# A change to a kernel

A Trainium2 kernel in Tile. Each change is traced through the code before it is run; then its result is given, and at the end why.

## The inputs

From the reference program:

~~~python
D_MODEL = 1024
BATCH = 1
SEQ = 256
DEPTH = 2
CHUNK = 64
N_MIXERS = 3
ALPHA = (2.0 * DEPTH) ** 0.25
BETA = (8.0 * DEPTH) ** -0.25
LN_EPS = 1e-5
RMS_EPS = 1e-6
SC_WIDTH = 3
MLA_HEADS = 8
QK_NOPE = 128
QK_ROPE = 64
V_HEAD = 128
Q_LORA = 3 * D_MODEL // 8
KV_LORA = D_MODEL // 4
ROPE_THETA = 10000.0
Q_BLOCK = 128
CONF_WIDTH = 31
D_FF = 4 * D_MODEL
N_A = len(range(0, DEPTH, N_MIXERS))
N_B = len(range(1, DEPTH, N_MIXERS))
N_C = len(range(2, DEPTH, N_MIXERS))
DEPTH_2 = 1
LEFT_CHUNKS = 8
BAND = LEFT_CHUNKS + 1
EPS = 1e-5
D_FF_2 = 2816
SSD_HEADS = 16
SSD_HEAD_DIM = 64
SSD_INNER = SSD_HEADS * SSD_HEAD_DIM
SSD_GROUPS = 2
SSD_STATE = 128
CONV_WIDTH = 4
CONV_DIM = SSD_INNER + 2 * SSD_GROUPS * SSD_STATE
ATT_HEADS = 8
ATT_HEAD_DIM = 64
ATT_INNER = ATT_HEADS * ATT_HEAD_DIM
MAX_REL = 256
MIX_WIDTH = SSD_INNER + ATT_INNER
PROJ_DIM = SSD_INNER + CONV_DIM + SSD_HEADS + 3 * ATT_INNER
_drawn_inputs = setup_inputs
def setup_inputs(seed=0):
    out = dict(first_inputs(seed))
    for name, value in second_inputs(seed + 1).items():
        if name != "x":
            out[name + "_2"] = value
    return out
def setup_inputs(seed=0):
    import zlib
    import numpy as np
    out = dict(_drawn_inputs(seed))
    spreads = {}
    factors = {'mla_g_q': 8.0,
     'mla_g_kv': 8.0,
     'ffn1_norm_2': 5.394,
     'mix_norm_2': 2.936,
     'conv_b_2': 15.315,
     'ssd_norm_2': 27.529,
     'rel_bias_2': 26.563,
     'ffn2_norm_2': 23.028,
     'final_norm_2': 22.773,
     'd_skip_2': 46.108}
    for name, (base, spread) in spreads.items():
        noise = np.random.default_rng([zlib.crc32(name.encode()), seed]).standard_normal(out[name].shape)
        drawn = base * np.exp(spread * noise) if base else spread * noise
        out[name] = __import__('jax').numpy.asarray(drawn.astype(out[name].dtype))
    for name, factor in factors.items():
        out[name] = (out[name] * factor).astype(out[name].dtype)
    return out
~~~

## The kernel

This version passes the check below. Parts that the changes do not touch are left out, as marked.

~~~python
from contextlib import ExitStack, nullcontext
import concourse.bass as bass
import concourse.tile as tile
from concourse import mybir
from concourse._compat import with_exitstack
from concourse.masks import make_identity
F32 = mybir.dt.float32
F32R = mybir.dt.float32r
BF16 = mybir.dt.bfloat16
AF = mybir.ActivationFunctionType
ALU = mybir.AluOpType
AX = mybir.AxisListType
ENG = mybir.EngineType
P = 128
D = 1024
S = 256
ALPHA = 4.0 ** 0.25
LN_EPS = 1e-5
MLA_EPS = 1e-6
RMS_EPS = 1e-5
D_FF = 4096
D_FF_2 = 2816
# ... lines 23 to 29 stand in the diff
W_BUFS = 11
WORK_BUFS = 36
BC_BUFS = 3
ALL = ("sc", "mlp0", "mla", "mlp1", "ffn1", "hyb", "ffn2")
def bank_heads(hh, b):
    return list(range(b, 8, 2)) if hh == 0 else [4 * (b // 2) + b % 2 + i for i in (0, 2)]
class Feat:
    def __init__(self, core, n):
        self.n = n
        m = (n + 1) // 2
        self.h = [core.work(F32R, "fh") for _ in range(m)]
        self.l = [core.work(F32R, "fl") for _ in range(m)]
    def full(self, k):
        s = slice((k % 2) * S, (k % 2) * S + S)
        return self.h[k // 2][:, s], self.l[k // 2][:, s]
    def half(self, k, hh):
        a = (k % 2) * S + hh * P
        return self.h[k // 2][:, a:a + P], self.l[k // 2][:, a:a + P]
    def pair(self, t, hh):
        s = slice(hh * P, hh * P + P)
        return (self.h[t].rearrange("p (c s) -> p c s", c=2)[:, :, s],
                self.l[t].rearrange("p (c s) -> p c s", c=2)[:, :, s])
class Wide:
    def __init__(self, core, n):
        self.n = n
        self.t = [core.work(F32R, "fx") for _ in range(n)]
# ... lines 56 to 59 left out
    def half(self, k, hh):
        a = hh * P
        return self.t[k][:, a:a + P], self.t[k][:, S + a:S + a + P]
class Core:
    def __init__(self, ctx, tc, t, out, phases):
# ... lines 65 to 68 left out
        self.const = pool("const", 1)
# ... lines 70 to 74 left out
        self.smallp = pool("small", 28)
        self.psp = pool("ps", 8, space=bass.MemoryType.PSUM)
        self.ident = self.const.tile([P, P], F32, tag="ident", name="ident")
        make_identity(nc, self.ident)
        self.nhalf = self.const.tile([P, 1], F32, tag="nhalf", name="nhalf")
        nc.vector.memset(self.nhalf, -0.5)
        self.x = [self.const.tile([P, D], F32, tag=f"x{i}", name=f"x{i}") for i in range(2)]
# ... lines 82 to 86 left out
        self.xT = None
        self.trq = []
        self.normq = []
    def work(self, dt=F32, name="wk"):
        return self.workp.tile([P, 512], dt, tag="work", name=name)
    def ps(self, name="ps"):
        return self.psp.tile([P, 512], F32, tag="ps", name=name)
    def small(self, n=16, name="sm", dt=F32):
        return self.smallp.tile([P, 32], dt, tag="small", name=name)[:, :n]
    def bc(self, src, n=D, name="bc"):
        t = self.bcp.tile([P, D], F32, tag="bc", name=name)
        self.nc.sync.dma_start(out=t[:, :n], in_=src.partition_broadcast(P))
# ... lines 99 to 107 left out
    def dma_ahead(self):
        while self.n_dma < len(self.plan) and self.n_dma < self.n_split + RAW_BUFS:
            src, nk, nn = self.plan[self.n_dma][:3]
            r = self.rawp.tile([P, SUB], F32, tag="raw", name="raw")
            if len(self.plan[self.n_dma]) > 3:
                self.nc.sync.dma_start(out=r.rearrange("p (b k n) -> p b k n", b=2, k=nk), in_=src)
            else:
                self.nc.sync.dma_start(out=r[:, :nk * nn].rearrange("p (k n) -> p k n", k=nk), in_=src)
            self.raw[self.n_dma] = r
            self.n_dma += 1
    def pump(self, n=99):
        nc = self.nc
        self.dma_ahead()
        while n > 0 and self.n_split < len(self.plan) and self.n_split < self.n_rel + W_BUFS:
            i = self.n_split
            _, nk, nn = self.plan[i][:3]
# ... lines 124 to 127 left out
            with self.tc.issue_after(self.gate[i]) if i in self.gate else nullcontext():
                nc.scalar.copy(h[:, :m], r[:, :m])
            nc.vector.tensor_tensor(out=l[:, :m], in0=r[:, :m], in1=h[:, :m].bitcast(F32), op=ALU.subtract)
# ... lines 131 to 149 left out
    def wcol(self, ps, xT, ws, c0):
        mm = self.nc.tensor.matmul
        parts = [(w[0][:, k, c0:c0 + P], w[1][:, k, c0:c0 + P]) for w in ws for k in range(w[0].shape[1])]
        for k, w in enumerate(parts):
            x = xT.full(k)
            mm(ps, lhsT=w[0], rhs=x[0], start=k == 0, stop=False)
            mm(ps, lhsT=w[0], rhs=x[1], start=False, stop=False)
        for k, w in enumerate(parts):
            mm(ps, lhsT=w[1], rhs=xT.full(k)[0], start=False, stop=k == len(parts) - 1)
    def wblock(self, ps, xT, ws, c0=0):
        for c in range(2):
            self.wcol(ps[:, c * S:(c + 1) * S], xT, ws, c0 + c * P)
    def wide(self, out, ws, c0):
        mm = self.nc.tensor.matmul
        xT, ps = self.xT, self.ps("wd")
        parts = [(w[0][:, k, c0:c0 + P], w[1][:, k, c0:c0 + P]) for w in ws for k in range(w[0].shape[1])]
        for k, w in enumerate(parts):
            mm(ps, lhsT=w[0], rhs=xT.both(k), start=k == 0, stop=False)
        for k, w in enumerate(parts):
            mm(ps[:, :S], lhsT=w[1], rhs=xT.full(k)[0], start=False, stop=k == len(parts) - 1)
        self.nc.scalar.copy(out, ps[:, S:])
        self.nc.vector.tensor_tensor(out=out, in0=ps[:, :S], in1=out, op=ALU.add)
# ... lines 172 to 176 left out
    def xblock(self, ps, xT, hh, ws):
        parts = [(w[0][:, k], w[1][:, k]) for w in ws for k in range(w[0].shape[1])]
        for k, w in enumerate(parts):
            self.mmx(ps, xT.half(k, hh), w, k == 0, k == len(parts) - 1)
    def xwide(self, ps, xT, hh, ws, k0):
        out = ps.rearrange("p (b n) -> p b n", b=2)
        for i in range(4):
            w = ws[i // 2]
            self.mmx(out, xT.half(k0 + i, hh), (w[0][:, i % 2], w[1][:, i % 2]), k0 + i == 0, k0 + i == 7)
# ... lines 186 to 189 left out
    def split_to(self, src, h, l):
        self.nc.scalar.copy(h, src)
        self.nc.vector.tensor_tensor(out=l, in0=src, in1=h.bitcast(F32), op=ALU.subtract)
    def split_pairs(self, ps, m, feat, t0, hh):
        to = []
        if isinstance(feat, Wide):
            for i in range(m):
                h, l = feat.half(2 * t0 + i, hh)
                to.append((ps[:, i * P:(i + 1) * P], h, l))
            m = 0
        for i in range(0, m, 2):
            j = min(2, m - i)
            h, l = feat.pair(t0 + i // 2, hh)
            to.append((ps[:, i * P:(i + j) * P].rearrange("p (c s) -> p c s", c=j), h[:, :j], l[:, :j]))
        for src, h, l in to:
            self.nc.scalar.copy(h, src)
        for src, h, l in to:
            self.nc.vector.tensor_tensor(out=l, in0=src, in1=h.bitcast(F32), op=ALU.subtract)
    def transpose_split(self, src, feat, k0, hh, n):
        for g in range(0, n, 4):
            m = min(4, n - g)
            ps = self.ps("tp")
            for i in range(m):
                self.nc.tensor.transpose(ps[:, i * P:(i + 1) * P], src[g + i], self.ident)
            self.split_pairs(ps, m, feat, (k0 + g) // 2, hh)
    def silu_ahead(self, src):
        self.nc.scalar.activation(self.small(1, "sa"), src[:, :1], AF.Silu)
    def later(self, f):
        self.trq.append(f)
# ... lines 219 to 226 left out
    def rstd(self, var, eps, var2=None, name="rstd"):
        r = self.small(1, name)
        if var2 is None:
            self.nc.vector.tensor_scalar(out=r, in0=var, scalar1=eps, scalar2=None, op0=ALU.add)
        else:
            self.nc.vector.scalar_tensor_tensor(out=r, in0=var, scalar=eps, in1=var2, op0=ALU.add, op1=ALU.add)
        self.nc.gpsimd.tensor_tensor(out=r, in0=r, in1=self.nhalf, op=ALU.pow)
        return r
    def layer_norm(self, hh, acc, g, b):
        nc, x = self.nc, self.x[hh]
        st = self.small(12, "bn")
        for n in range(2):
            s = slice(n * 512, n * 512 + 512)
            nc.vector.scalar_tensor_tensor(out=x[:, s], in0=x[:, s], scalar=ALPHA, in1=acc[n], op0=ALU.mult, op1=ALU.add)
            nc.vector.bn_stats(st[:, n * 6:n * 6 + 6], x[:, s])
        mv = self.small(2, "mv")
        nc.vector.bn_aggr(mv, st)
        r = self.rstd(mv[:, 1:2], LN_EPS)
        for n in range(2):
            s = slice(n * 512, n * 512 + 512)
            nc.vector.scalar_tensor_tensor(out=x[:, s], in0=x[:, s], scalar=mv[:, 0:1], in1=g[:, s], op0=ALU.subtract, op1=ALU.mult)
            last = nc.vector.scalar_tensor_tensor(out=x[:, s], in0=x[:, s], scalar=r, in1=b[:, s], op0=ALU.mult, op1=ALU.add)
        self.norm_end = last.ins
    def new_xT(self):
        self.xT = Wide(self, 8)
    def x_to_T(self, hh, src=None):
        src = src or [self.x[hh][:, k * P:(k + 1) * P] for k in range(8)]
        xT = self.xT
        self.transpose_split(src, xT, 0, hh, 8)
    def rms(self, hh, g, eps=RMS_EPS):
        nc, x = self.nc, self.x[hh]
        ss = self.small(2, "ss")
        hs = [self.work(name="rh") for _ in range(2)]
        for n in range(2):
            nc.scalar.activation(hs[n], x[:, n * 512:n * 512 + 512], AF.Square, scale=1.0 / 32.0, accum_out=ss[:, n:n + 1])
        r = self.rstd(ss[:, 0:1], eps, ss[:, 1:2])
        for n in range(2):
            s = slice(n * 512, n * 512 + 512)
            nc.vector.scalar_tensor_tensor(out=hs[n], in0=x[:, s], scalar=r, in1=g[:, s], op0=ALU.mult, op1=ALU.mult)
        self.last_h = hs
        return [hs[k // 4][:, (k % 4) * P:(k % 4 + 1) * P] for k in range(8)]
    def residual(self, hh, acc, c):
        nc, x = self.nc, self.x[hh]
        for n in range(2):
            s = slice(n * 512, n * 512 + 512)
            nc.vector.scalar_tensor_tensor(out=x[:, s], in0=acc[n], scalar=c, in1=x[:, s], op0=ALU.mult, op1=ALU.add)
    def prepare(self, hh):
        if self.next_gain is None:
            self.normq.append(lambda: self.x_to_T(hh))
        else:
            hs = self.rms(hh, self.g)
            self.normq.append(lambda: self.x_to_T(hh, hs))
    def out_chunk(self, acc, yT, k, hh, wt, first, last, ns=(0, 1)):
        for n in ns:
            s = slice(n * 512, n * 512 + 512)
            self.mmx(acc[n], yT.half(k, hh), (wt[0][:, 0, s], wt[1][:, 0, s]), first, last)
# ... lines 283 to 285 left out
        p = []
        for b in range(4):
            for o in (1, 2, 0):
                p += [self.packed(self.t["sc_w_in"][0, (o * D + b * S) // P + c], 8) for c in range(2)]
        return p + [self.w("sc_w_out", k, 1, 0, D) for k in range(8)]
    def start_sc(self):
        nc = self.nc
        src, nk, nn = self.plan[0]
        raw = self.rawp.tile([P, SUB], F32, tag="raw", name="raw")
        wh = self.whp.tile([P, SUB], F32R, tag="wh", name="wh")
# ... lines 296 to 312 stand in the diff
        self.new_xT()
        xT = self.xT
        def hi(n):
            nc.scalar.copy(h[:, half[n]], r[:, half[n]])
        def lo(n):
# ... lines 318 to 329 stand in the diff
        self.raw.pop(0)
        self.wt[0] = (h, l)
        self.n_split = 1
        self.dma_ahead()
    def sc(self, fin):
        nc, xT = self.nc, self.xT
        cw = self.const.tile([P, 3, 8], F32, tag="sccw", name="sccw")
        nc.sync.dma_start(out=cw, in_=self.t["sc_conv_w"])
        vT = Feat(self, 8)
        for b in range(4):
            for o in range(3):
# ... lines 341 to 346 left out
                elif o == 1:
                    u = self.work(name="u")
                    nc.vector.tensor_tensor(out=u, in0=c_sb, in1=g, op=ALU.mult)
                    v = self.work(name="v")
                    for c in range(2):
                        ct = 2 * b + c
                        uc, vc = u[:, c * S:(c + 1) * S], v[:, c * S:(c + 1) * S]
                        nc.scalar.activation(vc, uc, AF.Copy, scale=cw[:, 2, ct:ct + 1])
                        for j in (1, 2):
                            nc.vector.scalar_tensor_tensor(out=vc[:, j:], in0=uc[:, :S - j], scalar=cw[:, 2 - j, ct:ct + 1],
                                                           in1=vc[:, j:], op0=ALU.mult, op1=ALU.add)
                else:
                    y = self.work(name="y")
                    nc.vector.tensor_tensor(out=y, in0=v, in1=g, op=ALU.mult)
# ... lines 361 to 366 left out
    def constants(self):
        nc, const = self.nc, self.const
# ... lines 369 to 372 left out
        self.wdt = const.tile([P, 8, 32], F32R, tag="wdt", name="wdt")
        self.split_to(wdt, self.wdt[:, :, :16], self.wdt[:, :, 16:])
        self.par = const.tile([P, 3, 16], F32, tag="ssdp", name="ssdp")
        for i, n in enumerate(("dt_bias_2", "a_log_2", "d_skip_2")):
            nc.sync.dma_start(out=self.par[:, i, :], in_=self.t[n][0].partition_broadcast(P))
        self.cw = const.tile([P, 5, 12], F32, tag="cw2", name="cw2")
        nc.sync.dma_start(out=self.cw[:, :4, :], in_=self.t["conv_w_2"])
        nc.sync.dma_start(out=self.cw[:, 4, :], in_=self.t["conv_b_2"])
        self.fcol = const.tile([P, 2, 8], F32, tag="fcol", name="fcol")
        for i in range(2):
            nc.vector.tensor_copy(self.fcol[64 * i:64 * i + 64, 0, :], self.par[64 * i:64 * i + 64, 2, i::2])
        self.one = const.tile([P, 1], F32, tag="one", name="one")
        nc.vector.memset(self.one, 1.0)
        self.tri = const.tile([P, P], F32, tag="tri", name="tri")
# ... lines 387 to 394 stand in the diff
        gq, gkv = pt[:, :384], pt[:, 384:640]
        rt = pt[:, 640:].rearrange("p (h c r) -> p h c r", h=2, c=2)
        nc.sync.dma_start(out=gq, in_=self.t["mla_g_q"][0].partition_broadcast(P))
        nc.sync.dma_start(out=gkv, in_=self.t["mla_g_kv"][0].partition_broadcast(P))
        nc.sync.dma_start(out=rt, in_=self.t["c_rope"].rearrange("(h p) c r -> p h c r", p=P))
        self.mla_par = gq, gkv, rt
    def tail(self, acc, items, first, fin, flush_at):
        ws = self.take(len(items))
        self.load_norm()
        m = len(items) - 1
        for i, (f, k) in enumerate(items):
# ... lines 406 to 410 left out
        for i, (f, k) in enumerate(items):
# ... lines 412 to 417 left out
    def last_half(self, acc, items, ws, coef):
# ... lines 419 to 421 left out
        ss = self.small(4, "ss")
        sq, y = [[self.work(name=n) for _ in range(2)] for n in ("sq", "y")]
        parts = ((0, 512, 0, 512, acc[0], False), (512, S, 512, 512, acc[1], False), (768, S, 768, S, last, True))
        for j, (c, n, rc, rn, ps, start) in enumerate(parts):
            s = slice(c, c + n)
            for i, (f, k) in enumerate(items):
                self.mmx(ps[:, :n], f.half(k, 1), (ws[i][0][:, 0, s], ws[i][1][:, 0, s]), start and i == 0, i == m)
            r = slice(rc, rc + rn)
            nc.vector.scalar_tensor_tensor(out=x[:, r], in0=ps[:, :rn], scalar=coef, in1=x[:, r], op0=ALU.mult, op1=ALU.add)
            o = slice(c % 512, c % 512 + n)
            nc.scalar.activation(sq[c // 512][:, o], x[:, s], AF.Square, scale=1.0 / 32.0, accum_out=ss[:, j:j + 1])
            nc.vector.tensor_tensor(out=y[c // 512][:, o], in0=x[:, s], in1=g[:, s], op=ALU.mult)
            if j == 1:
                nc.vector.tensor_tensor(out=ss[:, 3:4], in0=ss[:, 0:1], in1=ss[:, 1:2], op=ALU.add)
        r = self.rstd(ss[:, 2:3], RMS_EPS, ss[:, 3:4])
        nc.vector.tensor_scalar(out=y[1], in0=y[1], scalar1=r, scalar2=None, op0=ALU.mult)
        nc.scalar.activation(y[0], y[0], AF.Copy, scale=r)
# ... lines 439 to 442 left out
    def mlp_order(self, nb, head, tail):
        o = []
        if head < nb:
            o.append(("a", head))
        na = head + 1
        for j in range(nb - tail):
            o.append(("b", j))
            if j >= head - 1 and na < nb:
                o.append(("a", na))
                na += 1
        while na < nb:
            o.append(("a", na))
# ... lines 455 to 463 left out
    def relu2(self, ps, n=512):
        nc = self.nc
        r = self.work(name="r")
        nc.scalar.activation(r[:, :n], ps[:, :n], AF.Relu)
# ... lines 468 to 470 left out
    def head_T(self, src, hT, j0, hh):
        def tr():
            tp = self.ps("tp")
            for i in range(4):
                self.nc.tensor.transpose(tp[:, i * P:(i + 1) * P], src[:, i * P:(i + 1) * P], self.ident)
            to = [(tp[:, i * S:(i + 1) * S].rearrange("p (c s) -> p c s", c=2), *hT[j0 + i].pair(0, hh)) for i in range(2)]
            for part, h, l in to:
                self.nc.scalar.copy(h, part)
            for part, h, l in to:
                self.nc.vector.tensor_tensor(out=l, in0=part, in1=h.bitcast(F32), op=ALU.subtract)
# ... lines 481 to 483 left out
        for hh in range(2):
# ... lines 485 to 487 left out
    def mlp(self, fin):
        nc, xT = self.nc, self.xT
# ... lines 490 to 492 left out
        for hh in range(2):
            for j in range(self.HEAD):
                if hh == 0:
                    ws.append(self.take(2, 0))
                if j % 2 == 0:
                    ps = self.ps("m1")
                self.xwide(ps, xT, hh, ws[j], 4 * (j % 2))
# ... lines 500 to 508 left out
        for c, j in self.mlp_order(nb, self.HEAD, self.TAIL):
            if c == "a":
# ... lines 511 to 515 left out
                nc.vector.scalar_tensor_tensor(out=r2, in0=s, scalar=0.0, in1=s, op0=ALU.max, op1=ALU.mult)
# ... lines 517 to 532 left out
    def ffn(self, fin):
        nc, xT = self.nc, self.xT
        nb = D_FF_2 // S
        hT = {j: Feat(self, 2) for j in range(self.HEAD2)}
        def gated(pg, pu):
# ... lines 538 to 540 left out
            nc.vector.tensor_tensor(out=p, in0=sg, in1=pu, op=ALU.mult)
            return p
        ws = []
        for hh in range(2):
            pg, pu = self.ps("pg"), self.ps("pu")
            for i in range(4):
                if hh == 0:
                    ws.append(self.take(2, 0))
                self.xwide((pg, pu)[i // 2], xT, hh, ws[i], 4 * (i % 2))
# ... lines 550 to 557 left out
        for c, j in self.mlp_order(nb, self.HEAD2, self.TAIL2):
            if c == "a":
                pss = []
                for o in range(2):
                    ws = self.take(2)
                    pss.append(self.wide_block(ws, "gu"))
# ... lines 564 to 578 left out
    def rope(self, src, dst, hh, nh):
# ... lines 580 to 582 left out
        bcst = lambda a, n: a.unsqueeze(1).to_broadcast([P, nh, n])
        nc.vector.tensor_tensor(out=m[:, :, :32], in0=src[:, :, 32:], in1=bcst(sinv[:, :32], 32), op=ALU.mult)
        nc.vector.tensor_tensor(out=m[:, :, 32:], in0=src[:, :, :32], in1=bcst(sinv[:, 32:], 32), op=ALU.mult)
        nc.vector.tensor_tensor(out=dst, in0=src, in1=bcst(cosv, 64), op=ALU.mult)
        nc.vector.tensor_tensor(out=dst, in0=dst, in1=m, op=ALU.add)
    def mla(self, fin):
        nc, xT = self.nc, self.xT
# ... lines 590 to 593 left out
        kp = [self.work(name="kp")[:, :P] for _ in range(2)]
# ... lines 595 to 598 left out
        def norm_part(ps, n, g, sc):
            h = self.work(name="ch")
            ss = self.small(1, "ss")
            nc.scalar.activation(h[:, :n], ps[:, :n], AF.Square, scale=sc, accum_out=ss)
            r = self.rstd(ss, MLA_EPS)
            nc.vector.scalar_tensor_tensor(out=h[:, :n], in0=ps[:, :n], scalar=r, in1=g, op0=ALU.mult, op1=ALU.mult)
            return h
        def chain_kv(hh, ps):
            h = norm_part(ps, 256, gkv, 1.0 / 16.0)
            self.rope(ps[:, 256:320].unsqueeze(1), kp[hh][:, 0:64].unsqueeze(1), hh, 1)
# ... lines 609 to 612 left out
        def kp_T():
            tp = self.ps("tp")
            for hh in range(2):
                nc.tensor.transpose(tp[:, hh * P:(hh + 1) * P], kp[hh], self.ident)
            nc.scalar.copy(kpeT[:, :S], tp[:, :S])
            for e in range(2):
                r = slice(64 * e, 64 * e + 64)
                nc.scalar.copy(kz[r, e * P:(e + 1) * P], tp[r, :P])
# ... lines 621 to 623 left out
        for hh in range(2):
# ... lines 625 to 627 left out
            self.xblock(pkv[:, :320], xT, hh, wdkv)
# ... lines 629 to 632 left out
            self.xblock(pq[:, :384], xT, hh, wdq)
# ... lines 634 to 642 left out
        qpeT = [self.work(name="qpeT") for _ in range(2)]
        def q_pe(hh):
            ps = self.ps("qpe")
            for g in range(2):
                o = ps[:, g * S:(g + 1) * S].rearrange("p (h r) -> p h r", r=64)
                for k in range(3):
                    v = lambda w: w[:, 0, :].rearrange("p (h r) -> p h r", r=192)[:, :, 128:192]
                    w = wuq[3 * g + k]
                    self.mmx(o, cqT.half(k, hh), (v(w[0]), v(w[1])), k == 0, k == 2)
            qpe = self.work(name="qpe")
            self.rope(ps.rearrange("p (h r) -> p h r", r=64), qpe.rearrange("p (h r) -> p h r", r=64), hh, 8)
            def tr():
                tp = self.ps("tp")
                for i in range(4):
                    nc.tensor.transpose(tp[:, i * P:(i + 1) * P], qpe[:, i * P:(i + 1) * P], self.ident)
                for i in range(2):
                    nc.scalar.copy(qpeT[i].rearrange("p (c s) -> p c s", c=2)[:, :, hh * P:(hh + 1) * P],
                                   tp[:, i * S:(i + 1) * S].rearrange("p (c s) -> p c s", c=2))
            self.later(tr)
        def v_proj(hh, n):
            ps = self.ps("v")
            s = slice(n * 512, n * 512 + 512)
            for k in range(2):
                self.mmx(ps, ckvT.half(k, hh), (wuv[k][0][:, 0, s], wuv[k][1][:, 0, s]), k == 0, k == 1)
            vt[hh][n] = self.work(name="vt")
            nc.scalar.copy(vt[hh][n], ps)
        kT, qT, pt = {}, {}, {}
        def k_proj(g):
            for i in (2 * g, 2 * g + 1):
                ps = self.ps("kT")
# ... lines 673 to 675 left out
        def q_proj(g):
            for i in (2 * g, 2 * g + 1):
                ps = self.ps("qT")
                for c in range(2):
                    self.wcol(ps[:, c * S:(c + 1) * S], cqT, wuq[3 * g:3 * g + 3], ((2 * i + c) % 4) * 192)
                qT[i] = self.work(name="qT")
                nc.vector.tensor_copy(qT[i], ps)
        oT = Feat(self, 8)
        def mask(ps, nk):
            nc.vector.memset(ps.rearrange("p (h k) -> p h k", k=nk)[:64, :, nk - 64:], NEG)
        def scores0(heads):
            ps = self.ps("sc")
            for i, h in enumerate(heads):
                o = ps[:, i * P:(i + 1) * P]
                c = (h % 2) * S
                nc.tensor.matmul(o, lhsT=qT[h // 2][:, c:c + P], rhs=kT[h // 2][:, c:c + P], start=True, stop=False)
# ... lines 692 to 695 left out
        def scores1(heads):
            banks = [self.ps("sc") for _ in range(2)]
            o = lambda i: banks[i % 2][:, (i // 2) * S:(i // 2 + 1) * S]
            def nope(i, start):
                h = heads[i]
                c = (h % 2) * S
                nc.tensor.matmul(o(i), lhsT=qT[h // 2][:, c + P:c + S], rhs=kT[h // 2][:, c:c + S], start=start, stop=not start)
            def rope(i, start):
                h = heads[i]
                c = ((h // 2) % 2) * S
                r = slice((h % 2) * 64, (h % 2) * 64 + 64)
# ... lines 707 to 710 left out
            for ps in banks:
                mask(ps, S)
            return [(ps, 1, heads[e::2]) for e, ps in enumerate(banks)]
        def soft(ps, hh, heads):
# ... lines 715 to 717 left out
            nc.vector.tensor_tensor(out=pv, in0=pv, in1=rc.unsqueeze(2).to_broadcast([P, len(heads), nk]), op=ALU.mult)
            for i, h in enumerate(heads):
# ... lines 720 to 724 left out
        def pv(hh, g, pT):
            out = self.ps("oT")
            for h in range(4):
                o, vs = out[:, h * P:(h + 1) * P], slice(h * P, (h + 1) * P)
# ... lines 729 to 751 left out
        sc = [scores0(heads(0))] + scores1(heads(0))
        for a in sc:
# ... lines 754 to 759 left out
        b0 = pv_T(1, 0)
        self.pump(2)
        sc = [scores0(heads(1))]
        pv(0, 0, a0)
        sc += scores1(heads(1))
        soft(*sc[0])
        pv(1, 0, b0)
        soft(*sc[1])
        self.pump(2)
        soft(*sc[2])
# ... lines 770 to 794 left out
    def softmax(self, src, nh, nk, scale):
        nc = self.nc
        v = src.rearrange("p (h k) -> p h k", k=nk)
        mx = self.small(nh, "mx")
        nc.vector.reduce_max(out=mx, in_=v, axis=AX.X)
        nb = self.small(nh, "nb")
        nc.vector.tensor_scalar(out=nb, in0=mx, scalar1=-scale, scalar2=None, op0=ALU.mult)
        p = self.work(name="pp")
        sm = self.small(nh, "sums")
        for i in range(nh):
            s = slice(i * nk, (i + 1) * nk)
            e = nc.scalar.activation(p[:, s], src[:, s], AF.Exp, bias=nb[:, i:i + 1], scale=scale, accum_out=sm[:, i:i + 1])
        self.exp_end = e.ins
        rc = self.small(nh, "rc")
        nc.vector.reciprocal(rc, sm)
        return p, rc
    def pT(self, parts):
        tp = self.ps("tp")
        n = len(parts)
        for i, a in enumerate(parts):
            self.nc.tensor.transpose(tp[:, i * P:(i + 1) * P], a, self.ident)
        t = self.work(name="pT")
        self.nc.scalar.copy(t[:, :n * P], tp[:, :n * P])
# ... lines 818 to 827 left out
    def hyb(self, fin):
        nc, xT = self.nc, self.xT
        tri, par, cw = self.tri, self.par, self.cw
        xin = self.small(32, "xin")
# ... lines 832 to 834 left out
        for hh in range(2):
            for o in range(2):
                ps = self.ps("vz")
                for i in range(2):
                    if hh == 0:
                        ws.append(self.take(2, 0))
                    self.xwide(ps, xT, hh, ws[2 * o + i], 4 * i)
# ... lines 842 to 847 left out
                if o == 0:
                    nc.scalar.copy(t, ps)
# ... lines 850 to 853 left out
                if hh == 1 and o == 0:
                    ps = self.ps("dt")
                    for k in range(8):
                        for i in range(2):
                            nc.tensor.matmul(ps[:32, :S], lhsT=self.wdt[:, k, :], rhs=xT.full(k)[i], start=k == 0 and i == 0, stop=k == 7 and i == 1)
                    dtT = self.work(name="dtT")
                    nc.scalar.copy(dtT[:32, :S], ps[:32, :S])
        ps = self.ps("dt")
        for hh in range(2):
            nc.tensor.transpose(ps[:, hh * 32:hh * 32 + 32], dtT[:32, hh * P:hh * P + P], self.ident[:32, :32])
        for hh in range(2):
            o = xin[:, hh * 16:hh * 16 + 16]
            nc.vector.tensor_tensor(out=o, in0=ps[:, hh * 32:hh * 32 + 16], in1=par[:, 0, :], op=ALU.add)
            nc.vector.tensor_tensor(out=o, in0=ps[:, hh * 32 + 16:hh * 32 + 32], in1=o, op=ALU.add)
# ... lines 868 to 870 left out
        def conv(b):
# ... lines 872 to 875 left out
            for c in range(2):
                ct = 2 * b + c
                uc, vc = u[:, c * S:(c + 1) * S], v[:, c * S:(c + 1) * S]
                nc.scalar.activation(vc, uc, AF.Identity, scale=cw[:, 3, ct:ct + 1], bias=cw[:, 4, ct:ct + 1])
                for j in (1, 2, 3):
                    nc.vector.scalar_tensor_tensor(out=vc[:, j:], in0=uc[:, :S - j], scalar=cw[:, 3 - j, ct:ct + 1],
                                                   in1=vc[:, j:], op0=ALU.mult, op1=ALU.add)
# ... lines 883 to 889 left out
        def gate_T():
            ps = self.ps("gcol")
            nc.tensor.transpose(ps[:, :8], grow, self.ident[:8, :8])
            nc.scalar.copy(self.fcol[:, 1, :], ps[:, :8])
            for i in range(2):
                szT[i] = self.work(name="z")
            for hh in range(2):
                tp = self.ps("tp")
                for i in range(4):
                    nc.tensor.transpose(tp[:, i * P:(i + 1) * P], sz0[hh][:, i * P:(i + 1) * P], self.ident)
                for i in range(2):
                    nc.scalar.copy(szT[i].rearrange("p (c s) -> p c s", c=2)[:, :, hh * P:(hh + 1) * P],
                                   tp[:, i * S:(i + 1) * S].rearrange("p (c s) -> p c s", c=2))
# ... lines 903 to 911 left out
        dt, dA, ea = self.small(32, "dt"), self.small(32, "dA"), self.small(16, "ea")
        dth, dtl = self.small(32, "dth", F32R), self.small(32, "dtl", F32R)
        e, s1, s2, q = (self.small(32, n) for n in ("e", "s1", "s2", "q"))
        nc.vector.scalar_tensor_tensor(out=e, in0=xin, scalar=-1.0, in1=xin, op0=ALU.mult, op1=ALU.max)
        nc.scalar.activation(e, e, AF.Exp, scale=-1.0)
        nc.scalar.activation(ea, par[:, 1, :], AF.Exp)
        nc.vector.tensor_scalar(out=q, in0=e, scalar1=2.0, scalar2=None, op0=ALU.add)
        nc.vector.reciprocal(q, q)
        nc.vector.tensor_tensor(out=s1, in0=e, in1=q, op=ALU.mult)
        nc.vector.tensor_tensor(out=s2, in0=s1, in1=s1, op=ALU.mult)
        nc.vector.tensor_scalar(out=q, in0=s2, scalar1=2.0 / 17.0, scalar2=2.0 / 15.0, op0=ALU.mult, op1=ALU.add)
        for c in (13.0, 11.0, 9.0, 7.0, 5.0, 3.0, 1.0):
            nc.vector.tensor_tensor(out=q, in0=q, in1=s2, op=ALU.mult)
            nc.vector.tensor_scalar(out=q, in0=q, scalar1=2.0 / c, scalar2=None, op0=ALU.add)
        nc.vector.tensor_tensor(out=q, in0=q, in1=s1, op=ALU.mult)
        nc.vector.scalar_tensor_tensor(out=dt, in0=xin, scalar=0.0, in1=q, op0=ALU.max, op1=ALU.add)
        for hh in range(2):
            s = slice(hh * 16, hh * 16 + 16)
            nc.vector.scalar_tensor_tensor(out=dA[:, s], in0=dt[:, s], scalar=-1.0, in1=ea, op0=ALU.mult, op1=ALU.mult)
        nc.vector.tensor_copy(dth, dA)
        nc.vector.tensor_tensor(out=dtl, in0=dA, in1=dth.bitcast(F32), op=ALU.subtract)
        cb = []
        def cbm():
            bT, cT = xbc.pop(4), xbc.pop(5)
            for g in range(2):
                ps = self.ps("cb")
                c = g * S
                nc.tensor.matmul(ps[:, :S], lhsT=bT[:, c:c + P], rhs=cT[:, c:c + S], start=True, stop=True)
                nc.tensor.matmul(ps[:, S:S + P], lhsT=bT[:, c + P:c + S], rhs=cT[:, c + P:c + S], start=True, stop=True)
                t = self.work(name="cb")
                nc.vector.tensor_tensor(out=t[:, :P], in0=ps[:, :P], in1=tri, op=ALU.mult)
                nc.vector.tensor_copy(t[:, P:S], ps[:, P:S])
                nc.vector.tensor_tensor(out=t[:, S:S + P], in0=ps[:, S:S + P], in1=tri, op=ALU.mult)
                cb.append(t)
        xs = [[None, None], [None, None]]
        def xs_T(n):
            for hh in range(2):
                tp = self.ps("tp")
                for i in range(4):
                    ct = 4 * n + i
# ... lines 952 to 1005 stand in the diff
        def y_mm(q4, wt):
            n = q4 // 2
            ps = self.ps("y")
            for c in range(2):
                i0 = 2 * c
                o = lambda e: ps[64 * e:64 * e + 64, c * S:(c + 1) * S]
                s = lambda e: slice((4 * q4 + i0 + e) % 8 * 64, (4 * q4 + i0 + e) % 8 * 64 + 64)
                for e in range(2):
                    nc.tensor.matmul(o(e), lhsT=xs[0][n][:, s(e)], rhs=wt[c][:, e * S:(e + 1) * S], start=True, stop=False)
                for e in range(2):
                    nc.tensor.matmul(o(e)[:, P:], lhsT=xs[1][n][:, s(e)], rhs=wt[2][:, (i0 + e) * P:(i0 + e + 1) * P], start=False, stop=True)
            return ps
        def y_gate(q4, ps):
            v, z = xbc[q4], szT[q4]
            for c in range(2):
                s = slice(c * S, (c + 1) * S)
                nc.vector.scalar_tensor_tensor(out=v[:, s], in0=v[:, s], scalar=self.fcol[:, 0, 2 * q4 + c:2 * q4 + c + 1], in1=ps[:, s],
                                               op0=ALU.mult, op1=ALU.add)
            nc.vector.tensor_tensor(out=v, in0=v, in1=z, op=ALU.mult)
            nc.scalar.activation(z, v, AF.Square, scale=1.0 / 32.0)
            if q4 == 0:
                nc.gpsimd.tensor_tensor(out=sqs, in0=z[:, :S], in1=z[:, S:], op=ALU.add)
            else:
                for c in range(2):
                    nc.gpsimd.tensor_tensor(out=sqs, in0=sqs, in1=z[:, c * S:(c + 1) * S], op=ALU.add)
            for c in range(2):
                s = slice(c * S, (c + 1) * S)
                nc.scalar.activation(yT.h[q4][:, s], v[:, s], AF.Copy, scale=self.fcol[:, 1, 2 * q4 + c:2 * q4 + c + 1])
            for c in range(2):
                s = slice(c * S, (c + 1) * S)
                nc.vector.scalar_tensor_tensor(out=yT.l[q4][:, s], in0=v[:, s], scalar=self.fcol[:, 1, 2 * q4 + c:2 * q4 + c + 1],
                                               in1=yT.h[q4][:, s].bitcast(F32), op0=ALU.mult, op1=ALU.subtract)
        ry = [None, None]
        def y_scale():
            ps = self.ps("ss")
            for hh in range(2):
                nc.tensor.matmul(ps[:, hh:hh + 1], lhsT=sqs[:, hh * P:(hh + 1) * P], rhs=self.one, start=True, stop=True)
            for hh in range(2):
                ry[hh] = self.rstd(ps[:, hh:hh + 1], RMS_EPS)
        pp = {}
        bias = {}
        def load_bias(hh, b):
            nk = P * (hh + 1)
            bt = self.work(name="bias")
# ... lines 1050 to 1067 stand in the diff
            p, rc = self.softmax(bias[hh, b], nh, nk, 1.0)
            pv = p.rearrange("p (h k) -> p h k", k=nk)
            nc.vector.tensor_tensor(out=pv, in0=pv, in1=rc.unsqueeze(2).to_broadcast([P, nh, nk]), op=ALU.mult)
            for i, h in enumerate(bank_heads(hh, b)):
                pp[hh, h] = p[:, i * nk:(i + 1) * nk]
        def att_T(hh, b):
            nh = 4 // (hh + 1)
            return self.pT([pp[hh, b * nh + i][:, c * P:(c + 1) * P] for i in range(nh) for c in range(hh + 1)])
        def att_mm(hh, b, pT, out):
            nh = 4 // (hh + 1)
            for i0 in range(0, nh, 2):
                pair = (b * nh + i0) // 2
                for c in range(hh + 1):
                    for e in range(2):
                        h = b * nh + i0 + e
                        a = ((i0 + e) * (hh + 1) + c) * P
                        nc.tensor.matmul(out[64 * e:64 * e + 64, pair * P:(pair + 1) * P], lhsT=vt[c][:, h * 64:h * 64 + 64], rhs=pT[:, a:a + P],
# ... lines 1085 to 1096 stand in the diff
        y0 = y_mm(0, w0)
# ... lines 1098 to 1113 stand in the diff
        for b in (2, 3):
            load_bias(1, b)
        y0 = y_mm(2, w0)
# ... lines 1117 to 1124 stand in the diff
        ch(0, 0)
        ch(1, 0)
        self.rel()
        y1 = y_mm(3, w1)
        for b in range(2):
            soft(0, b)
        y_gate(3, y1)
# ... lines 1132 to 1139 stand in the diff
        ch(0, 2)
        ch(1, 2)
        self.rel()
        for b in (2, 3):
            soft(1, b)
        ch(0, 3)
        ch(1, 3)
        self.rel()
        self.silu_ahead(pp[1, 7])
        ws += self.take(8, 0)
        pa = [att_T(0, 0)]
        ch(0, 4)
        pa.append(att_T(0, 1))
# ... lines 1153 to 1190 left out
    def run(self):
        nc, t = self.nc, self.t
        plans = {"sc": self.plan_sc, "mlp0": lambda: self.plan_mlp(0), "mla": self.plan_mla, "mlp1": lambda: self.plan_mlp(1),
                 "ffn1": lambda: self.plan_ffn(1), "hyb": self.plan_hyb, "ffn2": lambda: self.plan_ffn(2)}
        run = {"sc": self.sc, "mlp0": self.mlp, "mla": self.mla, "mlp1": self.mlp, "ffn1": self.ffn, "hyb": self.hyb, "ffn2": self.ffn}
        gain = {"ffn1": t["ffn1_norm_2"][0], "hyb": t["mix_norm_2"][0], "ffn2": t["ffn2_norm_2"][0], None: t["final_norm_2"]}
        ln = {"sc": ("ln_mix", 0), "mlp0": ("ln_ff", 0), "mla": ("ln_mix", 1), "mlp1": ("ln_ff", 1)}
# ... lines 1198 to 1204 left out
        if ph[0] == "sc":
# ... lines 1206 to 1215 left out
        if ph[0] != "sc":
            self.constants()
        for i, p in enumerate(ph):
# ... lines 1219 to 1225 left out
            def finish(hh, acc, p):
# ... lines 1227 to 1235 left out
                src = [self.x[hh][:, n * 512:n * 512 + 512] for n in range(2)]
                if self.next_gain is not None:
                    self.rms(hh, self.g)
                    src = self.last_h
                for n in range(2):
                    nc.sync.dma_start(out=self.out[0, hh * P:(hh + 1) * P, n * 512:n * 512 + 512], in_=src[n])
# ... lines 1242 to 1252 left out
def lay_out(inputs):
# ... lines 1254 to 1275 left out
    a["c_tri"] = np.triu(np.ones((P, P), np.float32))
# ... lines 1277 to 1290 left out
~~~

## The check

Each version is built for the chip and then run in the instruction-level simulator with its race detector on. The run must end, and the outputs must be finite and agree with the reference within bounds. A version can fail by a data race, a semaphore race, a deadlock, NaN or inf, wrong values, a read of memory that it has not written, or a refusal by the build. The simulator fills memory that was never written with NaN and refuses most reads of bytes that still belong to an earlier tile. Tile gives a tile its slot at its first write; tiles of one tag take their slots in the order in which the code first writes them, while other ready work may be reordered; a deadlock over slots is found when the kernel is built. The race detector takes semaphore waits and drains, with what follows from them, as order. Queue order serves between TensorE's matmuls and transposes, except in the row-tile case below; on another engine it does not order a compute instruction's write after an earlier compute instruction's read, whatever the distance. It also counts as data races, when nothing orders them, two engines on one PSUM bank and 32-partition quadrant, reads included; two matmuls from different row tiles of one tiling mode into one bank and quadrant; and two Pool instructions in which different Q7 cores both read or both write the same 16 partitions, the cores being counted from each operand's start partition. A wait on an engine's compute instruction covers its earlier compute instructions. Most reads of SBUF or PSUM bytes last written under another tensor's name are refused, padding included.

## Change 1, to the kernel above

~~~diff
--- before.py
+++ after.py
@@ -23,7 +23,7 @@
 NEG = -1e30
 MLA_SCALE = 192.0 ** -0.5
 PRIO = 10
-WARM = 10
+WARM = 6
 HOLD = 5
 SUB = 1024
 RAW_BUFS = 4
@@ -296,17 +296,9 @@
         wl = self.wlp.tile([P, SUB], F32R, tag="wl", name="wl")
         r, h, l = (a.rearrange("p (k n) -> p k n", k=nk) for a in (raw, wh, wl))
         half = (slice(0, nk // 2), slice(nk // 2, nk))
-        def load_x(hh, n):
-            s = slice(n * 512, n * 512 + 512)
-            nc.sync.dma_start(out=self.x[hh][:, s], in_=self.t["x"][0, hh * P:(hh + 1) * P, s])
-        def load_w(n):
-            nc.sync.dma_start(out=r[:, half[n]], in_=src[:, half[n]])
-        load_x(0, 0)
-        load_x(0, 1)
-        load_x(1, 0)
-        load_w(0)
-        load_x(1, 1)
-        load_w(1)
+        for hh in range(2):
+            nc.sync.dma_start(out=self.x[hh], in_=self.t["x"][0, hh * P:(hh + 1) * P, :])
+        nc.sync.dma_start(out=r, in_=src)
         self.raw[0] = raw
         self.n_dma = 1
         self.dma_ahead()
@@ -318,12 +310,19 @@
             nc.vector.tensor_tensor(out=l[:, half[n]], in0=r[:, half[n]], in1=h[:, half[n]].bitcast(F32), op=ALU.subtract)
         with self.tc.manual_schedule(engines={ENG.Activation, ENG.DVE, ENG.PE}):
             ps = self.ps("warm")
-            for i in range(WARM):
-                nc.tensor.transpose(ps[:, :P], self.ident, self.ident)
-            for hh, n in ((0, 0), (0, 1), (1, 0)):
+            def warm(n):
+                for i in range(n):
+                    nc.tensor.matmul(ps[:, :P], lhsT=self.ident, rhs=self.ident, start=True, stop=True)
+            def x_part(hh, n):
                 self.transpose_split([self.x[hh][:, k * P:(k + 1) * P] for k in range(4 * n, 4 * n + 4)], xT, 4 * n, hh, 4)
+            warm(WARM)
+            x_part(0, 0)
+            x_part(0, 1)
+            warm(2)
+            x_part(1, 0)
             hi(0)
-            self.transpose_split([self.x[1][:, k * P:(k + 1) * P] for k in range(4, 8)], xT, 4, 1, 4)
+            x_part(1, 1)
+            warm(4)
             hi(1)
             lo(0)
             lo(1)
@@ -387,8 +386,12 @@
         nc.sync.dma_start(out=self.tri, in_=self.t["c_tri"])
         self.ur = const.tile([P, P], F32R, tag="ur", name="ur")
         nc.vector.tensor_scalar(out=self.ur, in0=self.tri, scalar1=-1.0, scalar2=1.0, op0=ALU.mult, op1=ALU.add)
-        self.ones = const.tile([P, P], F32R, tag="onesr", name="onesr")
-        nc.vector.tensor_scalar(out=self.ones, in0=self.tri, scalar1=0.0, scalar2=1.0, op0=ALU.mult, op1=ALU.add)
+        self.mc = const.tile([P, P], F32R, tag="mc", name="mc")
+        m = self.tri[:, 63:64]
+        nc.vector.tensor_scalar(out=self.mc, in0=self.tri, scalar1=m, scalar2=None, op0=ALU.subtract)
+        self.pick = const.tile([P, 32], F32R, tag="pick", name="pick")
+        nc.vector.tensor_copy(self.pick[:, 16:], m.to_broadcast([P, 16]))
+        nc.vector.tensor_tensor(out=self.pick[:, :16], in0=self.ident[:, :16], in1=self.ident[:, 32:48], op=ALU.add)
     def mla_constants(self):
         nc = self.nc
         pt = self.const.tile([P, 896], F32, tag="mlap", name="mlap")
@@ -952,54 +955,59 @@
                     a = (ct % 2) * S + hh * P
                     nc.tensor.transpose(tp[:, i * P:(i + 1) * P], xbc[ct // 2][:, a:a + P], self.ident)
                 xs[hh][n] = self.work(name="xs")
-                nc.scalar.copy(xs[hh][n], tp)
+                d = dt[:, hh * 16 + 8 * n:hh * 16 + 8 * n + 8].unsqueeze(2).to_broadcast([P, 8, 64])
+                v = lambda a: a.rearrange("p (h f) -> p h f", f=64)
+                nc.vector.tensor_tensor(out=v(xs[hh][n]), in0=v(tp), in1=d, op=ALU.mult)
         qT, kT = [], []
         def qk(to):
             to.append(self.wide_block(self.take(2), "qk"))
             self.rel(2)
-        R = {}
-        def make_R(q4):
+        eb = [None, None]
+        cT = self.work(F32R, "cT")[:, :S]
+        def sums():
+            dq = self.work(F32R, "dq")
+            v = dq[:, :S].rearrange("p (h j d n) -> p h j d n", h=2, j=2, d=2)
+            nc.vector.tensor_scalar(out=dq[:, :S].rearrange("p (a b) -> p a b", a=2), in0=tri.unsqueeze(1).to_broadcast([P, 2, P]),
+                                    scalar1=0.0, scalar2=None, op0=ALU.mult)
+            nc.vector.tensor_scalar(out=cT[64:, :].rearrange("p (a b) -> p a b", a=2), in0=tri[64:, :].unsqueeze(1).to_broadcast([64, 2, P]),
+                                    scalar1=0.0, scalar2=None, op0=ALU.mult)
+            for j, part in enumerate((dth, dtl)):
+                for d in range(2):
+                    nc.vector.tensor_copy(v[:, :, j, d, :16], part.bitcast(F32).rearrange("p (h n) -> p h n", h=2))
+            ps = self.ps("cs")
             for hh in range(2):
-                for j, part in enumerate((dth, dtl)):
-                    r = self.work(F32R, "R")
-                    for i in range(4):
-                        h = hh * 16 + 4 * q4 + i
-                        a = part[:, h:h + 1].bitcast(F32)
-                        if j == 0:
-                            nc.scalar.activation(r[:, i * P:(i + 1) * P], tri, AF.Copy, scale=a)
-                        else:
-                            nc.gpsimd.tensor_scalar(out=r[:, i * P:(i + 1) * P], in0=tri, scalar1=a, scalar2=None, op0=ALU.mult)
-                    R[q4, hh, j] = r
+                for j in range(2):
+                    nc.tensor.matmul(ps[:64, hh * P:(hh + 1) * P], lhsT=v[:, hh, j].rearrange("p d n -> p (d n)"), rhs=self.mc, start=j == 0, stop=j == 1)
+            nc.scalar.copy(cT[:64, :], ps[:64, :S])
+            nc.vector.tensor_tensor(out=cT[32:64, :], in0=ps[32:64, :S], in1=cT[32:64, :].bitcast(F32), op=ALU.subtract)
+            ps = self.ps("eb")
+            for j, part in enumerate((dth, dtl)):
+                nc.tensor.matmul(ps[:, :32], lhsT=self.mc, rhs=part, start=j == 0, stop=j == 1)
+            for j, part in enumerate((dth, dtl)):
+                nc.tensor.matmul(ps[:, 32:48], lhsT=self.ur, rhs=part[:, :16], start=j == 0, stop=False)
+                nc.tensor.matmul(ps[:, 32:48], lhsT=self.pick[:, 16:17].to_broadcast([P, P]), rhs=part[:, 16:], start=False, stop=j == 1)
+            eb[0], eb[1] = self.small(32, "eb"), self.small(16, "eb")
+            nc.vector.tensor_copy(eb[0], ps[:, :32])
+            nc.vector.tensor_copy(eb[1], ps[:, 32:48])
         def seg(q4):
-            out = []
             c = cb[q4 // 2]
+            out = [self.work(name="dec") for _ in range(3)]
             for pr in range(2):
                 ps = self.ps("seg")
-                v = ps.rearrange("p (h l) -> p h l", l=S)
-                rr = lambda hh, j: R[q4, hh, j][:, pr * S:(pr + 1) * S].rearrange("p (h l) -> p h l", l=P)
                 h0 = 4 * q4 + 2 * pr
-                for j in range(2):
-                    nc.tensor.matmul(v[:, :, :P], lhsT=self.ur, rhs=rr(0, j), start=j == 0, stop=j == 1)
-                for j, part in enumerate((dth, dtl)):
-                    nc.tensor.matmul(v[:, :, P:], lhsT=self.ur, rhs=part[:, h0:h0 + 2].unsqueeze(2).to_broadcast([P, 2, P]), start=j == 0, stop=False)
-                for j in range(2):
-                    nc.tensor.matmul(v[:, :, P:], lhsT=self.ones, rhs=rr(1, j), start=False, stop=j == 1)
-                t = self.work(name="dec")
-                nc.scalar.activation(t, ps, AF.Exp)
                 for i in range(2):
-                    s = slice(i * S, (i + 1) * S)
-                    nc.vector.scalar_tensor_tensor(out=t[:, s], in0=t[:, s], scalar=dt[:, h0 + i:h0 + i + 1], in1=c[:, :S], op0=ALU.mult, op1=ALU.mult)
-                out.append(t)
-            ps = self.ps("seg")
-            for j in range(2):
-                nc.tensor.matmul(ps, lhsT=self.ur, rhs=R[q4, 1, j], start=j == 0, stop=j == 1)
-            t = self.work(name="dec")
-            nc.scalar.activation(t, ps, AF.Exp)
-            for i in range(4):
-                s = slice(i * P, (i + 1) * P)
-                h = 16 + 4 * q4 + i
-                nc.vector.scalar_tensor_tensor(out=t[:, s], in0=t[:, s], scalar=dt[:, h:h + 1], in1=c[:, S:S + P], op0=ALU.mult, op1=ALU.mult)
-            out.append(t)
+                    nc.tensor.matmul(ps[:, i * S:(i + 1) * S], lhsT=self.pick[:, h0 + i:h0 + i + 1].to_broadcast([P, P]), rhs=cT, start=True, stop=True)
+                for i in range(2):
+                    h, a = h0 + i, i * S
+                    for t, o, n, b in ((out[pr], a, 0, eb[0][:, h:h + 1]), (out[2], (2 * pr + i) * P, P, eb[0][:, 16 + h:17 + h])):
+                        nc.scalar.activation(t[:, o:o + P], ps[:, a + n:a + n + P], AF.Relu, bias=b, scale=-1.0)
+                    nc.scalar.activation(out[pr][:, a + P:a + S], ps[:, a + P:a + S], AF.Exp, bias=eb[1][:, h:h + 1])
+                v = out[pr].rearrange("p (h l) -> p h l", h=2)
+                nc.scalar.activation(v[:, :, :P], v[:, :, :P], AF.Exp, scale=-1.0)
+                nc.vector.tensor_tensor(out=v, in0=v, in1=c[:, :S].unsqueeze(1).to_broadcast([P, 2, S]), op=ALU.mult)
+            nc.scalar.activation(out[2], out[2], AF.Exp, scale=-1.0)
+            v = out[2].rearrange("p (h l) -> p h l", l=P)
+            nc.vector.tensor_tensor(out=v, in0=v, in1=c[:, S:S + P].unsqueeze(1).to_broadcast([P, 4, P]), op=ALU.mult)
             return out
         yT = Feat(self, 12)
         sqs = self.const.tile([P, S], F32, tag="sqs", name="sqs")
@@ -1050,18 +1058,23 @@
             bv = bt.rearrange("p (h k) -> p h k", k=nk)
             hs = bank_heads(hh, b)
             nc.sync.dma_start(out=bv, in_=self.t["c_rel"][hh * P:hh * P + P, hs[0]:hs[-1] + 1:2, :nk])
-            nc.gpsimd.memset(bv[:64, :, nk - 64:], NEG)
             bias[hh, b] = bt
-        def scores(hh, b):
+        def scores(hh, b0):
             nk = P * (hh + 1)
-            ps = self.ps("sc")
-            for i, h in enumerate(bank_heads(hh, b)):
-                pb = (h % 2) * 64
-                c = ((h // 2) % 2) * S
-                nc.tensor.matmul(ps[:, i * nk:(i + 1) * nk], lhsT=qT[h // 4][pb:pb + 64, c + hh * P:c + hh * P + P],
-                                 rhs=kT[h // 4][pb:pb + 64, c:c + nk], start=True, stop=True)
-            s = bias[hh, b]
-            nc.vector.scalar_tensor_tensor(out=s, in0=ps, scalar=0.125, in1=s, op0=ALU.mult, op1=ALU.add)
+            banks = [(self.ps("sc"), bank_heads(hh, b)) for b in (b0, b0 + 1)]
+            for i in range(512 // nk):
+                for ps, hs in banks:
+                    h = hs[i]
+                    pb = (h % 2) * 64
+                    c = ((h // 2) % 2) * S
+                    nc.tensor.matmul(ps[:, i * nk:(i + 1) * nk], lhsT=qT[h // 4][pb:pb + 64, c + hh * P:c + hh * P + P],
+                                     rhs=kT[h // 4][pb:pb + 64, c:c + nk], start=True, stop=True)
+            for b in (b0, b0 + 1):
+                bv = bias[hh, b].rearrange("p (h k) -> p h k", k=nk)
+                nc.gpsimd.memset(bv[:64, :, nk - 64:], NEG)
+            for b, (ps, hs) in zip((b0, b0 + 1), banks):
+                s = bias[hh, b]
+                nc.vector.scalar_tensor_tensor(out=s, in0=ps, scalar=0.125, in1=s, op0=ALU.mult, op1=ALU.add)
         def soft(hh, b):
             nk = P * (hh + 1)
             nh = 512 // nk
@@ -1085,12 +1098,11 @@
                                          start=c == 0, stop=c == hh)
         def att_end(hh, out):
             self.split_pairs(out, 4, yT, 4, hh)
-        make_R(0)
+        sums()
         qk(qT)
         cbm()
         xs_T(0)
         w0 = seg(0)
-        make_R(1)
         qk(kT)
         for b in range(2):
             load_bias(1, b)
@@ -1098,16 +1110,13 @@
         y_gate(0, y0)
         xs_T(1)
         w1 = seg(1)
-        make_R(2)
-        for b in range(2):
-            scores(1, b)
+        scores(1, 0)
         qk(qT)
         for b in range(2):
             soft(1, b)
         y1 = y_mm(1, w1)
         y_gate(1, y1)
         w0 = seg(2)
-        make_R(3)
         qk(kT)
         for b in range(2):
             load_bias(0, b)
@@ -1117,8 +1126,7 @@
         y_gate(2, y0)
         w1 = seg(3)
         pa1 = [att_T(1, b) for b in range(2)]
-        for b in range(2):
-            scores(0, b)
+        scores(0, 0)
         ws = self.take(4, 0)
         accy = self.new_acc()
         ch = lambda hh, k: self.out_chunk(accy[hh], yT, k, hh, ws[k], k == 0, k == 7)
@@ -1132,8 +1140,7 @@
         ch(0, 1)
         ch(1, 1)
         self.rel()
-        for b in (2, 3):
-            scores(1, b)
+        scores(1, 2)
         out1 = self.ps("ao")
         for b in range(2):
             att_mm(1, b, pa1[b], out1)
~~~

### Trace

**Step 1. Hunks in order.**
- `WARM` goes from 10 to 6.
- `start_sc` loads: two whole `self.x[hh]` DMAs and one whole `r` DMA replace six half loads.
- `start_sc` schedule: the warm-up transposes become `matmul`s on `ps[:, :P]`, issued as 6, 2 and 4 before, between and after the x transposes.
- `constants`: `self.ones` goes. `mc` [128,128] and `pick` [128,32], both F32R, arrive.
- `xs_T`: a DVE multiply by `dt` replaces the copy.
- `make_R` goes. `sums` adds work tiles `dq` and `cT`, PSUM tiles `cs` and `eb`, and two small tiles. `seg` is rewritten.
- `load_bias` loses its memset. `scores(hh, b0)` handles two banks and takes the memset.
- The call sequence follows these changes.

**Step 2. Loads.** `nc.sync.dma_start(out=self.x[hh], in_=...[0, hh*P:(hh+1)*P, :])` covers [128,1024], the bytes of the two former halves. `r` and `src` both carry (p, k, n), because the former code sliced both with `half[n]`, and 0..nk covers both halves. Every byte that `x_part` and `hi` read is written by these DMAs.

**Step 3. Warm-up.** Does the `warm` bank conflict with or starve anything? Only PE touches it, with K=128 every time, so there is no second row tile and no second engine; queue order serves here. `start=True, stop=True` gives each its own group, and nothing reads the result. The four `x_part` calls take one `tp` bank each, so five banks of eight are in use. On ACT, `hi(0)` still follows the split of (1,0), and `hi(1)` the split of (1,1). No wait leads back to a warm matmul.

**Step 4. Constants.** `mc[k,s] = tri[k,s] - tri[k,63]`; `c_tri` is `triu`, so tri[k,s] is 1 for k <= s, and mc holds only -1, 0 and 1, exact in F32R. `pick[:, :16]` is `ident[:, :16] + ident[:, 32:48]`: column h has ones at rows h and 32+h. `pick[:, 16:]` is tri[:,63], one for k <= 63. All 32 columns are written before use. No printed line still reads `self.ones`. Const grows by about 128 bytes per partition before padding.

**Step 5. `dq`.** 256 columns split as h=2, j=2, d=2 leaves n=32, while the copies fill only `:16`. Are columns 16 to 31 stale? The first `tensor_scalar` multiplies tri by 0.0 over all of `dq[:, :S]`, so they are zeros. `v[:, hh, j]` has d step 32 and n step 1, so `(d n)` merges into 64 columns, matching `ps[:64, ...]`.

For hh=0, j=0 starts and j=1 adds `dtl`; hh=1's start clears bits only after hh=0's group is complete. The result is row n = c_n(s) - c_n(63), and rows 32+n repeat it.

**Step 6. `cT`.** The matmul in `seg` contracts over 128 rows; who writes each?
- Rows 64 to 127 are zeroed by the second `tensor_scalar`.
- Rows 0 to 63 are written by `nc.scalar.copy(cT[:64, :], ps[:64, :S])`.
- Rows 32 to 63 are then replaced in place with `ps` minus the rounded copy.

So rows 0 to 15 hold high parts, rows 32 to 47 low parts, and the padding rows hold zeros. The DVE subtraction depends on the ACT copy through `cT`, so Tile also separates their accesses to the bank. Its PSUM and SBUF operands both start at partition 32. `cbm` assigns its own local `cT`, so the outer name is untouched.

**Step 7. `eb`.** Columns 0:32 are `mc`ᵀ·dA, giving c(s) - c(63) for both halves. Columns 32:48 start with `ur` (ones for k > s) on half 0, then add `pick[:, 16:17]` broadcast on half 1's heads: the rest of half 0 plus c1(63). The second start clears bits after the first group is complete, and the three later matmuls in 32:48 find bits set and add. Widths 32 and 16 match both copies.

Every stationary and moving operand here is an F32R tile in SBUF. The zero-step stationary operand is the unusual form. The Trainium skill's fast weight load constraint admits column steps from -1,023 to 1,024, which includes zero; the skill states no bar on a broadcast stationary operand.

**Step 8. `seg`.** Take q4=0, pr=0, i=0: h=0, a=0. `pick[:, 0:1]` broadcast gives every partition c_0(l), 256 columns with both halves side by side.
- `out[0][:, 0:128]` = Relu(c(s) - c(l)), then Exp with scale -1. For s <= l this is exp(c(l) - c(s)); for s > l it is finite and at most 1, and the tri-masked `cb` zeroes it.
- `out[2][:, 0:128]` uses columns 128:256 and `eb[0][:, 16]`, the half-1 pair.
- `out[0][:, 128:256]` = Exp(c1(l) - c1(63) + rest of half 0 + c1(63)), whose true argument is not positive.

At q4=1, pr=1, i=1: h=7, a=256, `out[2]` offset 384. The last, q4=3, gives h=15 and bias column 31, within bounds. `y_mm` reads `wt[c][:, e*S...]` and `wt[2][:, (i0+e)*P...]`, the same layout. The three `cb` parts meet the same blocks as before. Could Exp overflow? The Relu bounds two blocks and the sign bounds the third.

**Step 9. The `dt` factor.** It was per source partition and head on the weights; it is now on `xs`. `hh*16 + 8*n` for n=1, hh=1 is 24..31, eight heads by 64 columns. `xs[0]` feeds both half-0 blocks and `xs[1]` the third, matching the old `dt[:, h0+i]` and `dt[:, 16+...]`. D-skip reads `xbc`, not `xs`. The instruction has one PSUM tensor input, which is legal.

**Step 10. Precision.** The old code summed each interval directly; the new one subtracts two cumulative values. Does cancellation hurt? The row form keeps high plus low F32R parts, the column form is fp32 from split `dA`, and both are centred at token 63. The error scales with distance from the centre. The inputs' magnitudes are not printed, so a small error is likely but not provable.

**Step 11. `scores`.** For hh=1, b0=0 the banks hold heads 0,2 and 1,3: each bank has one parity, so one row tile (`pb` 0 or 64). For hh=0: evens and odds. Alternating the issue puts different row tiles side by side, but in different banks, so the conflict condition is not met. Every group in a bank finishes with `stop=True`.

The memset still follows the bias DMA and precedes the `scalar_tensor_tensor` on the same tile, and starts at partition 0. At `scores(1, 0)` only heads 0 to 3 are used, so `qT[0]` and `kT[0]` suffice. At `scores(1, 2)` four accumulators plus two banks make six.

**Step 12. Slots.** `cT` stays live until `seg(3)`, but four R tiles per `q4` disappear. `eb` adds two small tiles held to `seg(3)`; the two `softmax` calls before it write eight, far from 28. `dth` and `dtl` now end at `sums`. No cycle appears.

**Step 13. Weighing.** No printed line yields a race, stale read or wrong index. The riskiest new access is the full-height read of `cT`, closed by the zeroing of `cT[64:, :]` with the copy to `cT[:64, :]`. What remains is the build's view of broadcast stationary operands and the cancellation in Step 10. The forecast is a pass.

Verdict before the run: it passes the check (chance of passing: 82 in 100).

### Result

The version passed the check.

## Why change 1 passed

A near version produced NaN or inf:

~~~text
NonfiniteError: dt.float32@seg_7793_set:[[512, 128], [1, 128]]_acted has 6722 nonfinite elements, 41.02783203125%
~~~

From that version to this one:

~~~diff
--- before.py
+++ after.py
@@ -988,5 +988,5 @@
                 nc.tensor.matmul(ps[:, 32:48], lhsT=self.pick[:, 16:17].to_broadcast([P, P]), rhs=part[:, 16:], start=False, stop=j == 1)
             eb[0], eb[1] = self.small(32, "eb"), self.small(16, "eb")
-            nc.vector.tensor_scalar(out=eb[0], in0=ps[:, :32], scalar1=-1.0, scalar2=None, op0=ALU.mult)
+            nc.vector.tensor_copy(eb[0], ps[:, :32])
             nc.vector.tensor_copy(eb[1], ps[:, 32:48])
         def seg(q4):
@@ -1000,11 +1000,13 @@
                 for i in range(2):
                     h, a = h0 + i, i * S
-                    for t, o, n, b in ((out[pr], a, 0, eb[0][:, h:h + 1]), (out[pr], a + P, P, eb[1][:, h:h + 1]),
-                                       (out[2], (2 * pr + i) * P, P, eb[0][:, 16 + h:17 + h])):
-                        nc.scalar.activation(t[:, o:o + P], ps[:, a + n:a + n + P], AF.Exp, bias=b)
+                    for t, o, n, b in ((out[pr], a, 0, eb[0][:, h:h + 1]), (out[2], (2 * pr + i) * P, P, eb[0][:, 16 + h:17 + h])):
+                        nc.scalar.activation(t[:, o:o + P], ps[:, a + n:a + n + P], AF.Relu, bias=b, scale=-1.0)
+                    nc.scalar.activation(out[pr][:, a + P:a + S], ps[:, a + P:a + S], AF.Exp, bias=eb[1][:, h:h + 1])
                 v = out[pr].rearrange("p (h l) -> p h l", h=2)
-                nc.vector.scalar_tensor_tensor(out=v, in0=v, scalar=1.0, in1=c[:, :S].unsqueeze(1).to_broadcast([P, 2, S]), op0=ALU.min, op1=ALU.mult)
+                nc.scalar.activation(v[:, :, :P], v[:, :, :P], AF.Exp, scale=-1.0)
+                nc.vector.tensor_tensor(out=v, in0=v, in1=c[:, :S].unsqueeze(1).to_broadcast([P, 2, S]), op=ALU.mult)
+            nc.scalar.activation(out[2], out[2], AF.Exp, scale=-1.0)
             v = out[2].rearrange("p (h l) -> p h l", l=P)
-            nc.vector.scalar_tensor_tensor(out=v, in0=v, scalar=1.0, in1=c[:, S:S + P].unsqueeze(1).to_broadcast([P, 4, P]), op0=ALU.min, op1=ALU.mult)
+            nc.vector.tensor_tensor(out=v, in0=v, in1=c[:, S:S + P].unsqueeze(1).to_broadcast([P, 4, P]), op=ALU.mult)
             return out
         yT = Feat(self, 12)
~~~

The fragile place is the decay exponent in `seg`. Each head's row of cumulative sums is set against a per-partition value, so the half of a diagonal block that the mask in `cb` later zeroes has c(l) - c(s) for s > l, which is positive and can be large.

The near version put that straight into `AF.Exp` with `eb[0]` negated, and clamped with `op0=ALU.min` only afterwards. The message names an activation output of [128, 128] with 6722 nonfinite elements: 6722 of 16384, fewer than the 8128 pairs with s > l. That fits overflow in that triangle only; it is likely one of the calls biased by `eb[0]`, since the true argument with `eb[1]` is never positive. Taking the minimum with 1.0 later cannot help, because the deciding rule, applied in the message, refuses a nonfinite value on the way.

This version forms c(s) - c(l) with `AF.Relu, bias=b, scale=-1.0`, which turns every masked exponent into 0, and then `AF.Exp, scale=-1.0` gives at most 1. For s <= l Relu changes nothing beyond rounding. Hence `eb[0]` is copied with its sign kept. The unclamped `Exp` remains only for the `eb[1]` block.

On a chip. No chip run of this version is shown, and a pass in the simulator leaves that open.

The trace in hindsight. The forecast was right. Step 8 decided it: "The Relu bounds two blocks and the sign bounds the third" holds, and the Relu is what the near version lacked, though Step 13 ranked the `cT` read as riskiest and the near run failed at the Exp. Recounts hold: `cT` rows 0 to 15 and 32 to 47, bias column 31, offset 384, `dt` columns 24 to 31, eight small tiles from two `softmax` calls, four R tiles per `q4`.

The pass settles two doubts for build and simulator: the zero-step `pick` operand in Step 7 is accepted, and the cancellation in Step 10 stays within bounds. Step 7's cited fast weight load range is for non-fp32 weights, so it gave that operand no support. Step 11's four accumulators rest on `new_acc`, whose body is left out.

To carry over. Where a decay is rewritten from interval sums to a difference of cumulative sums, check the sign of the exponent in the part that a mask later zeroes. The bound has to come before the Exp, because this check refuses a nonfinite intermediate even if a later minimum or mask would remove it.
